# A change to a kernel

A Trainium2 kernel in Tile. Each change is traced through the code before it is run; then its result is given, and at the end why.

## The inputs

From the reference program:

~~~python
D_MODEL = 1024
BATCH = 1
SEQ = 512
DEPTH = 2
GRID_W = 64
CTX_LEN = 256
ROPE_THETA = 10000.0
NORM_EPS = 1e-6
NEG = -1e30
BRANCH_WIDTH = D_MODEL // 2
N_BRANCH = 3
A_HEAD = 64
A_HEADS = BRANCH_WIDTH // A_HEAD
A_DECAY_LORA = 64
A_ICLR_LORA = 64
A_GN_EPS = 64e-5
A_SHIFT_COLS = 3 * BRANCH_WIDTH + 2 * A_DECAY_LORA + 2 * A_ICLR_LORA
B_HEADS = 8
B_NOPE = 64
B_ROPE = 32
B_QK = B_NOPE + B_ROPE
B_V = BRANCH_WIDTH // B_HEADS
B_Q_LORA = 256
B_KV_LORA = 128
B_PROJ_COLS = B_Q_LORA + B_KV_LORA + B_ROPE
Q_BLOCK = 128
C_HEAD = 64
C_HEADS = BRANCH_WIDTH // C_HEAD
C_KV_HEADS = 2
C_GROUP = C_HEADS // C_KV_HEADS
C_KV_WIDTH = C_KV_HEADS * C_HEAD
C_PROJ_COLS = BRANCH_WIDTH + 2 * C_KV_WIDTH
WINDOW = 128
W_BLOCK = 128
N_IN = IN_CUTS[-1] + N_BRANCH * D_MODEL
kernel_name = "hybrid_rwkv7_mla_swa_diffusion_block"
_first_inputs = setup_inputs
_narrow_inputs = setup_inputs
~~~

The reference program's inputs, by name, type and shape:

~~~text
x: float32 [1, 512, 1024]
c: float32 [1, 1024]
ctx: float32 [1, 256, 1024]
c_ctx: float32 [1024]
ada_w: float32 [2, 1024, 3072]
ada_b: float32 [2, 3072]
norm_g: float32 [2, 1024]
w_in: float32 [2, 1024, 7584]
a_mu_prev: float32 [2, 1792]
a_mu_next: float32 [2, 1792]
a_w0: float32 [2, 2, 512]
a_w_up: float32 [2, 2, 64, 512]
a_a0: float32 [2, 2, 512]
a_a_up: float32 [2, 2, 64, 512]
a_k_k: float32 [2, 512]
a_k_a: float32 [2, 512]
a_r_k: float32 [2, 8, 64]
a_gn_g: float32 [2, 512]
a_gn_b: float32 [2, 512]
b_q_ln: float32 [2, 256]
b_kv_ln: float32 [2, 128]
b_w_uq: float32 [2, 256, 768]
b_w_ukv: float32 [2, 128, 1024]
b_qn_g: float32 [2, 96]
b_kn_g: float32 [2, 96]
c_qn_g: float32 [2, 64]
c_kn_g: float32 [2, 64]
c_sink: float32 [2, 8]
w_branch_out: float32 [2, 3, 512, 1024]
w_out: float32 [2, 1024, 1024]
~~~

## The kernel

This version passes the check below. Parts that the changes do not touch are left out, as marked.

~~~python
import math
from contextlib import ExitStack, contextmanager
from itertools import chain
import numpy as np
import concourse.bass as bass
import concourse.tile as tile
from concourse import mybir
F32 = mybir.dt.float32
F32R = mybir.dt.float32r
BF16 = mybir.dt.bfloat16
AF = mybir.ActivationFunctionType
ALU = mybir.AluOpType
AX = mybir.AxisListType
PSUM = bass.MemoryType.PSUM
DRAM = bass.MemoryType.DRAM
P = 128
T, NC, NL = 768, 256, 512
CTX, LAT = (0, NC), (NC, NL)
DM, KT = 1024, 8
NT = 60
T_R, T_K, T_V, T_WD, T_AD, T_GA = 0, 4, 8, 12, 13, 14
T_CQ, T_CKV, T_KR, T_GB, T_ZC, T_GC, T_ZG = 18, 20, 21, 22, 26, 32, 36
EPS, GN_EPS, NEG = 1e-6, 64e-5, -1e30
DECAY = math.exp(-0.5)
NCH = 12
GB, RB, CB = 2, 3, 2
FILL = (16, 40, (0, 1, 1))
NS, NG = 4, 3
PC = {}
_o = 0
for _n, _w in (("ada_b", 24), ("norm_g", 8), ("mup", 14), ("mun", 14), ("w0", 8), ("a0", 8), ("kk", 4),
               ("ka", 4), ("rk", 4), ("gng", 4), ("gnb", 4), ("qln", 2), ("kvln", 1)):
    PC[_n] = (_o, _w)
    _o += _w
NPP = _o
FC = {"bq": (0, 96), "bk": (96, 96), "cq": (192, 64), "ck": (256, 64), "sink": (320, 8)}
NFP = 328
CC = {}
_o = 0
for _n, _w in (("ident", 128), ("bones", 128), ("ones", 128), ("center", 128), ("ms", 64), ("mi", 64),
               ("sum4", 2), ("cosb", 128), ("sinb", 128), ("cosc", 256), ("sinc", 256)):
    CC[_n] = (_o, _w)
    _o += _w
NCST = _o
def build(tc, A, out, dbg=None):
    nc = tc.nc
    V, S, G, TE, DMA = nc.vector, nc.scalar, nc.gpsimd, nc.tensor, nc.sync
    WD = nc.scalar
    es = ExitStack()
    cpool = es.enter_context(tc.tile_pool(name="const", bufs=1))
    wpool = es.enter_context(tc.tile_pool(name="wts", bufs=2))
    spool = es.enter_context(tc.tile_pool(name="stage", bufs=2))
    gps = es.enter_context(tc.tile_pool(name="gps", bufs=2, space=PSUM))
    rps = es.enter_context(tc.tile_pool(name="rps", bufs=2, space=PSUM))
    dpool = es.enter_context(tc.tile_pool(name="scr", bufs=1, space=DRAM))
    bands = {}
    @contextmanager
    def band(b):
        keep, mine = tc.cur_priority, bands.get(b, b * 1000000)
        tc.cur_priority = mine
        yield
        bands[b] = tc.cur_priority
        tc.cur_priority = keep
    def mark(label):
        if dbg is not None:
            dbg.append((label, nc.next_id()))
    cst = cpool.tile([P, NCST], F32, name="cst")
    DMA.dma_start(cst, A["cst"])
    C = {n: cst[:, o:o + w] for n, (o, w) in CC.items()}
    ident, bones, ones = C["ident"], C["bones"], C["ones"]
    kbias = cpool.tile([P, 3], F32, name="kbias")
    V.memset(kbias[:, 0:1], EPS)
    V.memset(kbias[:, 1:2], GN_EPS)
    V.memset(kbias[:, 2:3], 10.0 * math.log(2.0))
    b_eps, b_gn, b_kk = kbias[:, 0:1], kbias[:, 1:2], kbias[:, 2:3]
    win = cpool.tile([P, 3, P], BF16, name="win")
    V.tensor_copy(win[:, 0], ident)
    G.memset(win[:, 1:3], 0.0)
    G.affine_select(win[:, 1], win[:, 1], [[1, P]], ALU.is_ge, NEG, base=0, channel_multiplier=-1)
    G.affine_select(win[:, 2], win[:, 2], [[-1, P]], ALU.is_ge, NEG, base=0, channel_multiplier=1)
    c2 = cpool.tile([P, KT, 2], F32, name="c2")
    DMA.dma_start(c2, A["c2"])
    sc2 = cpool.tile([P, KT, 2], F32, name="sc2")
    S.activation(sc2, c2, AF.Tanh, scale=0.5)
    V.scalar_tensor_tensor(sc2, sc2, 1.0, c2, ALU.add, ALU.mult)
    V.tensor_scalar(sc2, sc2, 0.5, None, ALU.mult)
    sc4 = cpool.tile([P, KT, 4], F32R, name="sc4")
    V.tensor_copy(sc4[:, :, 0:2], sc2)
    V.tensor_tensor(sc4[:, :, 2:4], sc2, sc4[:, :, 0:2].bitcast(F32), ALU.subtract)
    def scr(name, shape):
        return dpool.tile(shape, F32, name=name)
    th_zg = [scr(f"thzg{l}", [24, P, T]) for l in range(2)]
    m_d = [scr(f"md{l}", [8, P, T]) for l in range(2)]
    yg_d = [scr(f"ygd{l}", [12, P, T]) for l in range(2)]
    g_d = [scr(f"gd{l}", [12, P, T]) for l in range(2)]
    zb_d = [scr(f"zbd{l}", [10, P, T]) for l in range(2)]
    x_d = scr("xd", [P, KT, T])
    ar_d = [scr(f"ard{l}", [P, NCH, 2, 8, 64]) for l in range(2)]
    bk_d = [scr(f"bkd{l}", [P, NCH, 8, 2, 64]) for l in range(2)]
    v_d = [scr(f"vd{l}", [64, NCH, 2, 8, 64]) for l in range(2)]
    tt_d = [scr(f"ttd{l}", [P, 8, NCH, 64]) for l in range(2)]
    bv_d = [scr(f"bvd{l}", [4, P, T]) for l in range(2)]
    line = {"on": False, "last": None}
    def queued(i):
        if line["on"] and line["last"] is not None:
            tc.add_manual_dep(i.ins, line["last"].name, mybir.DependencyInfo(
                mybir.DependencyClass.NoSync, mybir.DependencyReason.DATA), reason="line")
        line["last"] = i.ins
    @contextmanager
    def in_line():
        line["on"] = True
        yield
        line["on"] = False
    def mm(o, l, r, start=True, stop=True, **kw):
        queued(TE.matmul(o, l, r, start=start, stop=stop, **kw))
    def transpose(o, i, idn):
        queued(TE.transpose(o, i, idn))
    def split_w(src, shape, tag, bufs=2, pool=wpool, fbufs=4, eng=G, queue=WD):
        w32 = pool.tile(shape, F32, tag=tag + "f", name=tag + "f", bufs=fbufs)
        queue.dma_start(w32.rearrange("p a f -> p (a f)") if len(shape) > len(src.shape) else w32, src)
        wh = pool.tile(shape, F32R, tag=tag + "h", name=tag + "h", bufs=bufs)
        wl = pool.tile(shape, F32R, tag=tag + "l", name=tag + "l", bufs=bufs)
        S.copy(wh, w32)
        eng.tensor_tensor(wl, w32, wh.bitcast(F32), ALU.subtract)
        return wh, wl
    SERVE = -1
    def gemm_steps(src, nk, xh, xl, segs, bank=None, side=iter(())):
        ps = [(rps.tile([P, 512], F32, tag=bank, name="gc", bufs=CB) if bank and n == 512 else
               gps.tile([P, 512], F32, tag="g", name="g", bufs=GB))[:, 0:n] for (s0, n) in segs]
        for k0 in range(0, nk, 4):
            with band(SERVE):
                wh, wl = split_w(src[:, k0:k0 + 4, :], [P, 4, P], "w")
            for k in range(k0, k0 + 4):
                for (s0, n), p in zip(segs, ps):
                    for a, (wt, xt) in enumerate(((wh, xh), (wh, xl), (wl, xh))):
                        mm(p, wt[:, k - k0, :], xt[:, k, s0:s0 + n], start=(k == 0 and a == 0),
                           stop=(k == nk - 1 and a == 2))
                yield
            for _ in zip(range(1 + k0 // 4), side):
                pass
        return ps
    def gemm(*a, **kw):
        g = gemm_steps(*a, **kw)
        while True:
            try:
                next(g)
            except StopIteration as e:
                return e.value
    def ada(l, pp, mod, parts, engs, pool=None):
        o, w = PC["ada_b"]
        opts = dict(pool=pool, fbufs=12, bufs=3, queue=DMA) if pool else {}
        def bank(shape, name):
            if pool:
                return rps.tile(shape, F32, tag="c", name=name, bufs=CB)
            return gps.tile(shape, F32, tag="m", name=name, bufs=1)
        for q in parts:
            ps = bank([4, 512], "modps")
            for k in range(KT):
                with band(SERVE):
                    wh, wl = split_w(A["ada_w"][l, q, k], [P, 4, P], "w", eng=engs[k % len(engs)], **opts)
                    for i, wt in enumerate((wh, wl)):
                        mm(ps, sc4[:, k, :], wt.rearrange("p a f -> p (a f)"), start=(k == 0 and i == 0),
                           stop=(k == KT - 1 and i == 1))
                yield
            row = spool.tile([P, T], F32, tag="st", name="row", bufs=2)[0:4]
            V.tensor_copy(row[:, 0:512], ps)
            pt = bank([P, 4, 2], "modpt")
            for i in range(4):
                mm(pt[:, i, :], row[:, i * P:(i + 1) * P], C["sum4"][0:4, :])
            f = slice(4 * q, 4 * q + 4)
            V.tensor_tensor(mod[:, f], pt, pp[:, o + 4 * q:o + 4 * q + 4].unsqueeze(2).to_broadcast([P, 4, 2]), ALU.add)
    def params(l):
        pp = cpool.tile([P, NPP], F32, tag="pp", name="pp", bufs=2)
        DMA.dma_start(pp, A["pp"][l])
        fp = cpool.tile([P, NFP], F32, tag="fp", name="fp", bufs=2)
        DMA.dma_start(fp, A["fp"][l])
        D = {n: pp[:, o:o + w] for n, (o, w) in PC.items()}
        der = cpool.tile([P, 14 + 8 + 8 + 4 + 4], F32, tag="der", name="der", bufs=2)
        c0 = der[:, 0:14]
        V.tensor_tensor(c0, D["mup"], D["mun"], ALU.add)
        V.tensor_scalar(c0, c0, -1.0, 1.0, ALU.mult, ALU.add)
        V.tensor_scalar(der[:, 14:22], D["w0"], 0.5, None, ALU.mult)
        V.tensor_scalar(der[:, 22:30], D["a0"], 0.5, None, ALU.mult)
        V.tensor_scalar(der[:, 30:34], D["ka"], 0.5, None, ALU.mult)
        V.tensor_scalar(der[:, 34:38], D["ka"], -0.5, 1.0, ALU.mult, ALU.add)
        D.update(c0=c0, w0h=der[:, 14:22], a0h=der[:, 22:30], ka1=der[:, 30:34], ka0=der[:, 34:38])
        F = {n: fp[:, o:o + w] for n, (o, w) in FC.items()}
        return pp, D, F
    def psum_bcast(cols, tag="r"):
        return rps.tile([P, cols], F32, tag=tag, name="pr", bufs=RB)
    def head(l, xs, D, mod, hh, hl, more=iter(())):
        gs = cpool.tile([P, KT, 2], F32, tag="gs", name="gs", bufs=2)
        with tc.tile_pool(name="headp", bufs=2) as hp:
            acc = hp.tile([P, T], F32, name="acc", bufs=1)
            for k in range(KT):
                if k == 0:
                    S.activation(acc, xs[:, k, :], AF.Square)
                else:
                    sq = hp.tile([P, T], F32, tag="sq", name="sq")
                    S.activation(sq, xs[:, k, :], AF.Square)
                    (G if l == 0 else V).tensor_tensor(acc, acc, sq, ALU.add)
            rs = hp.tile([P, T], F32, name="rs", bufs=1)
# ... lines 203 to 207 left out
            for k in range(KT):
# ... lines 209 to 214 left out
                t = hp.tile([P, T], F32, tag="ht", name="ht")
# ... lines 216 to 221 left out
    EV, OD, ALL = slice(0, 64), slice(64, 128), slice(0, P)
    halves = (EV, OD)
    BOTH = (LAT, CTX)
    def nat(ap, d, s0, n, rows=ALL):
        if d == 0:
            return ap[rows, s0:s0 + n]
        return ap[rows, s0 + n - 1:(s0 - 1 if s0 else None):-1]
    def nat3(ap, d, s0, n, rows=ALL):
        return nat(ap, d, s0, n, rows).rearrange("p (c t) -> p c t", t=64)
    def zphase(l, D, hh, hl, last, DL):
        W = A["w_in"][l]
        segs_r = (LAT,) if last else BOTH
        def shifted(j, dst, segs):
            c0, mp, mn = D["c0"][:, j:j + 1], D["mup"][:, j:j + 1], D["mun"][:, j:j + 1]
            for (s0, n), p in zip(segs, gemm(W[j], KT, hh, hl, segs, "c")):
                S.activation(dst[:, s0:s0 + n], p, AF.Copy, scale=c0)
                V.scalar_tensor_tensor(dst[:, s0 + 1:s0 + n], p[:, 0:n - 1], mp, dst[:, s0 + 1:s0 + n],
                                       ALU.mult, ALU.add)
                V.scalar_tensor_tensor(dst[:, s0:s0 + n - 1], p[:, 1:n], mn, dst[:, s0:s0 + n - 1],
                                       ALU.mult, ALU.add)
        with tc.tile_pool(name="zp", bufs=1, reuse_waits="tile") as rp:
            def big(name, shape=None, bufs=1):
                return rp.tile(shape or [P, T], F32, tag=name, name=name, bufs=bufs)
            def tmp():
                return rp.tile([P, T], F32, tag="t3", name="t3", bufs=8)
# ... lines 247 to 264 left out
            for p in range(4):
                def c1(n, j=p):
                    return D[n][:, j:j + 1]
# ... lines 268 to 277 left out
                for d, src in enumerate((vT, vr)):
                    vt = tmp().rearrange("p (b c) -> p b c", c=P)
                    for (s0, n) in BOTH:
                        b0, nb = s0 // P, n // P
                        ps = rps.tile([P, nb, P], F32, tag="r", name="vps", bufs=RB)
# ... lines 283 to 285 left out
                    for h in range(2):
                        for par in range(2):
                            DMA.dma_start(v_d[l][:, h:NCH:2, par, 2 * p + d, :],
                                          vt[64 * h:64 * h + 64, :, 64 * par:64 * par + 64])
                ks = big("ks")
                for d in range(2):
# ... lines 292 to 299 left out
                    V.tensor_tensor_scan(cum, chunk, th, 0.0, ALU.mult, ALU.add)
                    Ep = big("Ep", [P, NCH, 65], 2)
                    G.memset(Ep[:, :, 0:1], 1.0)
                    cum3 = cum.rearrange("p (c t) -> p c t", t=64)
                    S.activation(Ep[:, :, 1:65], cum3, AF.Exp, scale=-DECAY)
                    V.tensor_copy(DL[:, :, 2 * p + d], Ep[:, :, 64])
                    Em = big("Em", [P, NCH, 64])
                    S.activation(Em, cum3, AF.Exp, scale=DECAY)
                    tha = tmp()
# ... lines 309 to 316 left out
                    at, rt = tmp(), tmp()
                    bk = big("bk", [P, NCH, 2, 64])
                    for (s0, n) in BOTH:
                        c, sl = slice(s0 // 64, (s0 + n) // 64), slice(s0, s0 + n)
                        V.tensor_tensor(at[:, sl].rearrange("p (c t) -> p c t", t=64), nat3(kkn, d, s0, n),
                                        Ep[:, c, 0:64], ALU.mult)
                        if (s0, n) in segs_r:
                            V.tensor_tensor(rt[:, sl].rearrange("p (c t) -> p c t", t=64), nat3(rT, d, s0, n),
                                            Ep[:, c, 1:65], ALU.mult)
                        V.scalar_tensor_tensor(bk[:, c, 0, :], nat3(tha, d, s0, n), -0.5, Em[:, c, :],
                                               ALU.mult, ALU.mult)
                        V.tensor_tensor(bk[:, c, 1, :], nat3(kd, d, s0, n), Em[:, c, :], ALU.mult)
                    pd = 2 * p + d
                    rc0 = segs_r[-1][0] // 64
                    at3, rt3 = (x.rearrange("p (c t) -> p c t", t=64) for x in (at, rt))
                    for par, rows in enumerate(halves):
                        DMA.dma_start(ar_d[l][rows, :, par, pd, :], at3[rows])
                        DMA.dma_start(ar_d[l][rows, rc0:NCH, 1 - par, pd, :], rt3[rows, rc0:NCH])
                    DMA.dma_start(bk_d[l][EV, :, pd], bk[EV])
                    for i in range(2):
                        DMA.dma_start(bk_d[l][OD, :, pd, 1 - i, :], bk[OD, :, i, :])
                    tt = tmp().rearrange("p (c t) -> p c t", t=64)
                    for (s0, n) in BOTH:
                        c0, c1_ = s0 // 64, (s0 + n) // 64
                        ps = psum_bcast(n)
                        for c in range(c0, c1_):
                            for rows in halves:
                                mm(ps[rows, 64 * (c - c0):64 * (c - c0) + 64], bk[rows, c, 0, :],
                                   at[rows, 64 * c:64 * c + 64])
                        S.copy(tt[:, c0:c1_], ps)
                    DMA.dma_start(tt_d[l][:, pd], tt)
                    if d:
                        G.tensor_tensor(ks, ks, kd, ALU.add)
                for (s0, n) in segs_r:
                    sl = slice(s0, s0 + n)
                    V.scalar_tensor_tensor(ks[:, sl], rT[:, sl], c1("rk"), ks[:, sl], ALU.mult, ALU.mult)
                    ps = psum_bcast(n)
                    mm(ps, bones, ks[:, sl])
                    V.tensor_tensor(ks[:, sl], ps, vT[:, sl], ALU.mult)
                    DMA.dma_start(bv_d[l][p][:, sl], ks[:, sl])
    def rwkv(l, D, last, DL, B, pace, zlast):
        segs_r = (LAT,) if last else BOTH
        with tc.tile_pool(name="rw", bufs=1, reuse_waits="tile") as rp:
            yo = rp.tile([P, 4, T], F32, name="yo")
            st = {"seen": set(), "S": None}
            parts, YB = {}, {}
            def scores(i):
                if i < NCH:
                    parts[i] = yield from rwkv_scores(l, last, rp, i)
            def invert(g):
                if g < NG:
                    YB[g] = rp.tile([P, 32, 64], F32, tag="YB", name="YB", bufs=2)
                    yield from rwkv_inverse(l, rp, g, YB[g])
            def rest(*gens):
                for g in gens:
                    for _ in g:
                        pass
            with band(B + 1):
                rest(scores(0), scores(1), invert(0))
            with band(B + 4), tc.issue_after(zlast):
                pace(FILL[1])
            with band(B + 1), in_line():
                ahead = iter(())
                for i in range(NCH):
                    if i % NS == 0:
                        rest(ahead)
                        ahead = invert(i // NS + 1)
                    nxt = scores(i + 2)
                    step = rwkv_step(l, last, i, yo, st, DL, rp, parts.pop(i), YB[i // NS])
                    for n in FILL[2]:
                        next(step, None)
                        next(nxt, None)
                        if i % NS == NS - 1:
                            next(ahead, None)
                        pace(n)
                    rest(step, nxt)
                    if i % NS < NS - 1:
                        next(ahead, None)
                mark('rwO'+str(l))
                readout(l, D, rp, yo, segs_r)
    def readout(l, D, rp, yo, segs):
        var = [rp.tile([P, 2, T], F32, tag="AR", name="var", bufs=4) for _ in range(2)]
        for (s0, n) in segs:
            sl = slice(s0, s0 + n)
            for p in range(4):
                y = yo[:, p, sl]
                ps = psum_bcast(n)
                mm(ps, C["center"], y)
                S.copy(y, ps)
                sq = rp.tile([P, 512], F32, tag="Rs", name="sq", bufs=1)[:, 0:n]
                S.activation(sq, y, AF.Square)
                ps = psum_bcast(n)
                mm(ps, bones, sq)
                V.tensor_scalar(var[p // 2][:, p % 2, sl], ps, 1.0 / 64, None, ALU.mult)
        sl = slice(segs[-1][0], T)
        for v in var:
            S.activation(v[:, :, sl], v[:, :, sl], AF.Ln, bias=b_gn)
        for v in var:
            S.activation(v[:, :, sl], v[:, :, sl], AF.Exp, scale=-0.5)
        for p in range(4):
            for (s0, n) in segs:
                sl = slice(s0, s0 + n)
                ro = rp.tile([P, 2, 512], F32, tag="UV", name="ro", bufs=4)
                bv, gt = ro[:, 0, 0:n], ro[:, 1, 0:n]
                y = yo[:, p, sl]
                DMA.dma_start(bv, bv_d[l][p][:, sl])
                DMA.dma_start(gt, g_d[l][p][:, sl])
                V.scalar_tensor_tensor(y, y, D["gng"][:, p:p + 1], var[p // 2][:, p % 2, sl], ALU.mult, ALU.mult)
                V.scalar_tensor_tensor(y, y, D["gnb"][:, p:p + 1], bv, ALU.add, ALU.add)
                V.scalar_tensor_tensor(y, gt, 0.5, y, ALU.mult, ALU.mult)
                DMA.dma_start(yg_d[l][p][:, sl], y)
    def rwkv_scores(l, last, rp, i):
        mark('rwS'+str(l))
        has_r = i >= 4 or not last
        AR = rp.tile([P, 3, 8, 64], F32, tag="AR", name="AR", bufs=4)
        BK = rp.tile([P, 8, 2, 64], F32, tag="BK", name="BK", bufs=3)
        UV = rp.tile([P, 2, 8, 64], F32, tag="UV", name="UV", bufs=4)
        DMA.dma_start(BK, bk_d[l][:, i])
        if has_r:
            DMA.dma_start(AR[EV, 0:2], ar_d[l][EV, i])
            DMA.dma_start(AR[OD, 1:3], ar_d[l][OD, i])
        else:
            DMA.dma_start(AR[EV, 0], ar_d[l][EV, i, 0])
            DMA.dma_start(AR[OD, 2], ar_d[l][OD, i, 1])
        DMA.dma_start(UV[OD, 0], v_d[l][:, i, 0])
        DMA.dma_start(UV[EV, 1], v_d[l][:, i, 1])
        def msk(m, rows):
            a = C[m][rows].unsqueeze(1)
            return a.to_broadcast([a.shape[0], 4, 64])
        TR = rp.tile([P, 8, 2, 64], F32, tag="TR", name="TR", bufs=3)
        BKs = rp.tile([P, 2, 8, 64], F32, tag="BKs", name="BKs", bufs=2)
        for q in range(2):
            pds = slice(4 * q, 4 * q + 4)
            pss = [rps.tile([P, 4, P], F32, tag="r", name="scps", bufs=RB) for _ in range(2)]
# ... lines 451 to 457 left out
            for par, rows in enumerate(halves):
                ps, oth, a0 = pss[par], halves[1 - par], 64 * par
                V.tensor_tensor(AR[oth, 2 * par, pds, :], ps[oth, :, a0:a0 + 64], msk("ms", oth), ALU.mult)
                if has_r:
                    V.tensor_tensor(TR[:, pds, par, :], ps[:, :, 64 - a0:128 - a0], msk("mi", ALL), ALU.mult)
            yield
            mark('rwS'+str(l))
        pss = [rps.tile([P, 8, 64], F32, tag="r", name="bkp", bufs=RB) for _ in range(2)]
        for pd in range(8):
# ... lines 467 to 471 left out
    def rwkv_inverse(l, rp, g, YB):
        mark('rwI'+str(l))
        TT = rp.tile([P, 8, NS, 64], F32, tag="TT", name="TT")
        cs = slice(g * NS, (g + 1) * NS)
# ... lines 476 to 478 left out
        inv = rp.tile([P, 1536], F32, tag="inv", name="inv")
        MB, tmp = inv[:, 0:1024], inv[:, 1024:1536]
        YK = YB[:, :, 32:64]
# ... lines 482 to 488 left out
        for j in range(30, 0, -1):
# ... lines 490 to 494 left out
            if j in (22, 12):
                yield
                mark('rwI'+str(l))
        V.transpose(YB[:, :, 0:32].rearrange("p n j -> p j n"), YK)
        mark('rwL'+str(l))
        V.transpose(MB.rearrange("p (n j) -> p n j", j=32), YB[:, :, 0:32])
        for b0 in (32, 96):
            S.copy(YB[b0:b0 + 32, :, 32:64], YB[b0:b0 + 32, :, 0:32])
        X13 = MB.rearrange("p (n j) -> p n j", j=32)
        yield
        mark('rwL'+str(l))
        for n0 in range(0, 32, 16):
            zp = rps.tile([P, 16, 32], F32, tag="r", name="zp", bufs=RB)
# ... lines 508 to 511 left out
            S.copy(z3, zp)
            yield
            mark('rwL'+str(l))
            yp = rps.tile([P, 16, 32], F32, tag="r", name="yp", bufs=RB)
            for n in range(16):
# ... lines 517 to 522 left out
    def rwkv_step(l, last, i, yo, st, DL, rp, parts, YB):
        mark('rwC'+str(l))
        AR, UV, TR, BKs = parts
        has_r = i >= 4 or not last
        if i == 0:
            for par, rows in enumerate(halves):
                G.memset(UV[rows, par], 0.0)
        else:
            S.copy(UV[EV, 0, :, :], st["S"][EV])
            V.tensor_copy(UV[OD, 1, :, :], st["S"][OD])
        S0 = st["S"]
        Rp = rps.tile([P, 8, 64], F32, tag="c", name="Rp", bufs=CB)
        for pd in range(8):
            for par, rows in enumerate(halves):
                mm(Rp[rows, pd, :], AR[:, 2 * par, pd, :], UV[:, par, pd, :])
        Rs = rp.tile([P, 8, 64], F32, tag="Rs", name="Rs", bufs=1)
        S.copy(Rs, Rp)
        yield
        mark('rwC'+str(l))
        Up = rps.tile([P, 8, 64], F32, tag="c", name="Up", bufs=CB)
        for pd in range(8):
            for rows in halves:
                mm(Up[rows, pd, :], YB[rows, NS * pd + i % NS, :], Rs[rows, pd, :])
        S.copy(UV[EV, 0, :, :], Up[EV])
        V.tensor_copy(UV[OD, 1, :, :], Up[OD])
        yield
        mark('rwC'+str(l))
        So = rp.tile([P, 8, 64], F32, tag="So", name="So", bufs=2)
        if i < NCH - 1:
            Sp = rps.tile([P, 8, 64], F32, tag="c", name="Sp", bufs=CB)
            for pd in range(8):
                for par, rows in enumerate(halves):
                    mm(Sp[rows, pd, :], BKs[:, par, pd, :], UV[:, par, pd, :])
            dl = DL[:, i, :].unsqueeze(2).to_broadcast([P, 8, 64])
            if i > 0:
                V.tensor_tensor(So, S0, Sp, ALU.add)
                V.tensor_tensor(So, So, dl, ALU.mult)
            else:
                V.tensor_tensor(So, Sp, dl, ALU.mult)
        st["S"] = So
        if has_r:
            Yp = rps.tile([P, 8, 64], F32, tag="r", name="Yp", bufs=RB)
            for pd in range(8):
                if i > 0:
                    for par, rows in enumerate(halves):
                        mm(Yp[rows, pd, :], S0[rows, pd, :], AR[rows, 1, pd, :], start=(pd == 0),
                           stop=False, skip_group_check=True)
            for pd in range(8):
                for par, rows in enumerate(halves):
                    mm(Yp[rows, pd, :], UV[:, par, pd, :], TR[:, pd, par, :], start=(i == 0 and pd == 0),
                       stop=True, skip_group_check=True)
            for d in range(2):
                t0 = i * 64 if d == 0 else ((3 - i) * 64 if i < 4 else (15 - i) * 64)
                o_ = yo[:, :, t0:t0 + 64] if d == 0 else yo[:, :, t0 + 63:(t0 - 1 if t0 else None):-1]
                if t0 in st["seen"]:
                    V.tensor_tensor(o_, o_, Yp[:, d:8:2, :], ALU.add)
                else:
                    S.copy(o_, Yp[:, d:8:2, :])
                    st["seen"].add(t0)
    def proj(l, hh, hl, j, dst, segs, kind, side):
        t = spool.tile([P, T], F32, tag="st", name="st", bufs=2)
        ps = yield from gemm_steps(A["w_in"][l][j], KT, hh, hl, segs, None, side)
        with band(SERVE):
            for (s0, n), p in zip(segs, ps):
                sl = slice(s0, s0 + n)
                if kind == "raw":
                    S.copy(t[:, sl], p)
                else:
                    S.activation(t[:, sl], p, AF.Tanh, scale=0.5)
                    if kind == "silu":
                        V.scalar_tensor_tensor(t[:, sl], t[:, sl], 1.0, p, ALU.add, ALU.mult)
            s0 = segs[-1][0]
            DMA.dma_start(dst[:, s0:T], t[:, s0:T])
    def gate_out(l, slot, y, segs):
        for (s0, n) in segs:
            g = spool.tile([P, 512], F32, tag="gt", name="gt", bufs=2)
            DMA.dma_start(g[:, 0:n], g_d[l][slot][:, s0:s0 + n])
            V.scalar_tensor_tensor(g[:, 0:n], g[:, 0:n], 0.5, y[:, s0:s0 + n], ALU.mult, ALU.mult)
            DMA.dma_start(yg_d[l][slot][:, s0:s0 + n], g[:, 0:n])
    def gated(*a):
        gate_out(*a)
        yield
    def bc_h(ap, nh, w):
        return ap.unsqueeze(1).to_broadcast([P, nh, w])
    def rope(ap, x, cos, sin, cols):
        n, w = x.shape[1:]
        t1 = ap.tile([P, cols], F32, tag="rp1", name="rp1", bufs=2)[:, 0:n * w]
        t2 = ap.tile([P, cols], F32, tag="rp2", name="rp2", bufs=2)[:, 0:n * w]
        def halves_of(a):
            return a.rearrange("p n (a b i) -> p n a b i", a=2, b=2)
        V.tensor_tensor(t1.rearrange("p (n f) -> p n f", f=w), x, cos, ALU.mult)
        a2, x5, s5 = (halves_of(a) for a in (t2.rearrange("p (n f) -> p n f", f=w), x, sin))
        for b in range(2):
            V.tensor_tensor(a2[:, :, :, b], x5[:, :, :, 1 - b], s5[:, :, :, b], ALU.mult)
        V.tensor_tensor(x, t1.rearrange("p (n f) -> p n f", f=w), t2.rearrange("p (n f) -> p n f", f=w), ALU.add)
    def rsqrt_small(ap, x, scale):
        S.activation(x, x, AF.Ln, bias=b_eps, scale=scale)
        S.activation(x, x, AF.Exp, scale=-0.5)
# ... lines 621 to 639 left out
    def max_tile(last):
        if last:
            return gps.tile([P, 512], F32, tag="g", name="mps", bufs=GB)
        return rps.tile([P, 512], F32, tag="r", name="mps", bufs=RB)
    def row_max(ps, mx):
        V.tensor_reduce(mx, ps, AX.X, ALU.max)
    def max_rows(mx, r0, nt, row, out, eng):
        rows = slice(r0, r0 + nt)
        ps = rps.tile([P, P], F32, tag="c", name="mxp", bufs=CB)
        mm(ps[rows], mx, ident)
        V.tensor_scalar(row[rows], ps[rows], -1.0, None, ALU.mult)
        eng.tensor_tensor(out.rearrange("p (t q) -> p t q", q=P),
                        row[rows].bitcast(F32).unsqueeze(1).to_broadcast([nt, nt, P]),
                        ident[rows, rows].unsqueeze(2).to_broadcast([nt, nt, P]), ALU.mult)
    def probs(ap, st, n, scale, acc, first, bufs, eng=V):
        hi = ap.tile([P, 512], F32R, tag="ph", name="ph", bufs=bufs)[:, 0:n]
        lo = ap.tile([P, 512], F32R, tag="pl", name="pl", bufs=bufs)[:, 0:n]
        e = acc if first else ap.tile([P, 512], F32, tag="pe", name="pe", bufs=bufs)[:, 0:n]
        S.activation(e, st, AF.Exp, scale=scale)
        S.copy(hi, e)
        eng.tensor_tensor(lo, e, hi.bitcast(F32), ALU.subtract)
        if not first:
            G.tensor_tensor(acc, acc, e, ALU.add)
        return hi, lo
    def normalise(ap, yps, acc, n, y, extra=()):
        h = n // 2
        tb = ap.tile([P, 256], F32, tag="tb", name="tb", bufs=2)[:, 0:h]
# ... lines 667 to 670 left out
        V.tensor_tensor(tb[hi], tb[hi], yps[hi, h:n], ALU.add)
        yield
        sps = rps.tile([P, 256], F32, tag="c", name="sps", bufs=CB)[:, 0:h]
        for a, c0 in ((lo, 0), (hi, h)):
# ... lines 675 to 678 left out
        rec = ap.tile([P, 256], F32, tag="rec", name="rec", bufs=2)[:, 0:h]
# ... lines 680 to 682 left out
    def value_sums(n):
        if n == 512:
            return gps.tile([P, 512], F32, tag="m", name="yps", bufs=1)
        return rps.tile([P, 512], F32, tag="c", name="ypc", bufs=CB)[:, 0:n]
    def mla(l, D, F, last, filler):
# ... lines 688 to 690 left out
        with tc.tile_pool(name="mla", bufs=1, reuse_waits="tile") as ap:
            qt = ap.tile([P, 6 - tq0, 8, 96], F32, name="qt")
            kt = ap.tile([P, 6, 8, 96], F32, name="kt")
            vh = ap.tile([P, 6, 8, 2, 64], F32R, name="vh")
            with tc.tile_pool(name="mlap", bufs=1, reuse_waits="tile") as pp:
                krt = pp.tile([P, 6, 32], F32, name="krt")
                cqh = pp.tile([P, 3, T], F32R, name="cqh")
                cql = pp.tile([P, 3, T], F32R, name="cql")
                rawt = pp.tile([P, 3, T], F32, name="rawt")
                krr = pp.tile([32, T], F32, name="krr")
# ... lines 701 to 704 left out
                ps = rps.tile([P, 6, 32], F32, tag="r", name="krp", bufs=RB)
# ... lines 706 to 712 left out
                rs = pp.tile([P, 2 * T], F32, name="rs")
                for (o, s0, n, j0, nj, g) in srcs:
                    ps = psum_bcast(n)
                    for j in range(nj):
                        sqr = pp.tile([P, 512], F32, tag="sqs", name="sqr", bufs=2)
# ... lines 718 to 730 left out
                skr = pp.tile([P, 6], F32, name="skr")
                sq = pp.tile([P, 512], F32, tag="sqs", name="sqs", bufs=2)
# ... lines 733 to 735 left out
                ss = pp.tile([P, 2, 6, 8], F32, name="ss")
# ... lines 737 to 742 left out
            with tc.tile_pool(name="mlah", bufs=1, reuse_waits="tile") as hp:
                mla_heads(l, last, hp, qt, kt, vh, scale, tq0, filler)
    def mla_project(l, F, ap, g, cqh, cql, krt, skr, qt, kt, vh, ss, tq0):
# ... lines 746 to 748 left out
        for t in range(6):
            ts_ = slice(t * P, (t + 1) * P)
            if t >= tq0:
                ps = rps.tile([P, 384], F32, tag="r", name="qps", bufs=RB)
# ... lines 753 to 757 left out
                sq = ap.tile([P, 512], F32, tag="sqs", name="sqs", bufs=2)
# ... lines 759 to 761 left out
            ps = rps.tile([P, 512], F32, tag="c", name="kvps", bufs=CB)
            for n_, (a, w) in enumerate(((cqh, wkh), (cqh, wkl), (cql, wkh))):
                mm(ps, a[:, 2, ts_], w, start=(n_ == 0), stop=(n_ == 2))
            sq = ap.tile([P, 512], F32, tag="sqs", name="sqs", bufs=2)
# ... lines 766 to 788 left out
    def mla_heads(l, last, ap, qt, kt, vh, scale, tq0, filler):
        nt = 6 - tq0
        xr = slice(96, 96 + nt)
        segs = (LAT,) if last else (LAT, CTX)
        bufs = 4 if last else 3
        khs = [ap.tile([P, T], F32R, name=f"kh{i}") for i in range(2)]
        qhs = [ap.tile([P, T], F32R, name=f"qh{i}") for i in range(2)]
# ... lines 796 to 798 left out
        def prepare(hd):
            kh, qh = khs[hd % 2], qhs[hd % 2]
            kl = ap.tile([96, T], F32R, tag="kl", name="kl", bufs=2)
            ql = ap.tile([96, T], F32R, tag="ql", name="ql", bufs=2)
            for x, xh, xl, t0 in ((kt, kh, kl, 0), (qt, qh, ql, tq0)):
                for ta, tb in ((0, 2), (2, 6)):
                    if ta < t0:
                        continue
                    ps = rps.tile([96, (tb - ta) * P], F32, tag="c", name="trp", bufs=CB)
# ... lines 808 to 811 left out
                    V.tensor_tensor(xl[:, sl], ps, xh[0:96, sl].bitcast(F32), ALU.subtract)
            yield
            mx = ap.tile([P, 2, 6], F32, tag="mx", name="mx", bufs=2)
            for t in range(tq0, 6):
# ... lines 816 to 819 left out
                if t in (3, 5):
                    yield
            V.tensor_tensor(mx[:, 0, 2:6], mx[:, 0, 2:6], mx[:, 1, 2:6], ALU.max)
            row = ap.tile([P, P], F32R, tag="row", name="row", bufs=2)
            max_rows(mx[:, 0, tq0:6], 96, nt, row, qh[xr, tq0 * P:T], G if last else V)
            heads[hd] = kh, kl, qh, ql
        def attend(hd):
            kh, kl, qh, ql = heads[hd]
            par = hd % 2
            if par == 0:
                ys[hd // 2] = ap.tile([P, T], F32, tag="y", name="ymla", bufs=2)
            y = ys[hd // 2]
            acc = ap.tile([P, T], F32, tag="acc", name="acc", bufs=2)
            sums = {}
            def values(k, s0, n, hi, lo, nk):
                if k == 0:
                    sums[s0] = value_sums(n)
                for pt in (hi, lo):
                    mm(sums[s0], vh[:, k, hd].rearrange("p s f -> p (s f)"), pt, start=(k == 0 and pt is hi),
                       stop=(k == nk - 1 and pt is lo))
                if k == nk - 1:
                    later.append(normalise(ap, sums[s0], acc[:, s0:s0 + n], n, y[64 * par:64 * par + 64, s0:s0 + n]))
                    next(later[-1])
            late = []
            for k in range(6):
                ks = slice(k * P, (k + 1) * P)
                for (s0, n) in segs:
# ... lines 847 to 849 left out
                    st = rps.tile([P, 512], F32, tag="r", name="stp", bufs=RB)[:, 0:n]
# ... lines 851 to 854 left out
                    while len(late) > bufs - 2:
                        values(*late.pop(0))
                yield
            for a in late:
                values(*a)
# ... lines 860 to 862 left out
    def gqa(l, D, F, last, filler):
# ... lines 864 to 866 left out
        with tc.tile_pool(name="gqa", bufs=1, reuse_waits="tile") as ap:
            KA = ap.tile([P, 2, T], F32R, name="KA")
            QA = ap.tile([P, 8, T], F32R, name="QA")
            KB = ap.tile([P, 2, 2, T], F32R, name="KB")
            QB = ap.tile([P, 8, T], F32R, name="QB")
            vh = ap.tile([P, 6, 2, 2, 64], F32R, name="vh")
            sink8 = ap.tile([P, 8], F32, name="sink8")
            V.tensor_scalar(sink8, F["sink"], 1.0 / scale, None, ALU.mult)
            with tc.tile_pool(name="gqap", bufs=1, reuse_waits="tile") as pp:
                gqa_prepare(l, F, last, pp, KA, KB, QA, QB, vh, tq0)
            with tc.tile_pool(name="gqah", bufs=1, reuse_waits="tile") as hp:
                gqa_heads(l, F, last, hp, KA, KB, QA, QB, vh, sink8, scale, tq0, filler)
    def gqa_prepare(l, F, last, ap, KA, KB, QA, QB, vh, tq0):
        for kv in range(2):
            S.copy(KA[64:64 + 6 - tq0, kv], ones[64:64 + 6 - tq0, 0:1].to_broadcast([6 - tq0, T]))
        raw = ap.tile([P, 6, T], F32, name="raw")
# ... lines 883 to 885 left out
        qt = ap.tile([P, 6, 8, 64], F32, name="qt")
        kt = ap.tile([P, 6, 2, 64], F32, name="kt")
        ss = ap.tile([P, 6, 10], F32, name="ss")
# ... lines 889 to 891 left out
        for t in range(6):
            ts_ = slice(t * P, (t + 1) * P)
            if t >= tq0:
                ps = rps.tile([P, 512], F32, tag="r", name="qps", bufs=RB)
# ... lines 896 to 898 left out
                sq = ap.tile([P, 512], F32, tag="sqs", name="sqs", bufs=2)
# ... lines 900 to 902 left out
            ps = rps.tile([P, 256], F32, tag="c", name="kps", bufs=CB)
# ... lines 904 to 907 left out
            sq = ap.tile([P, 512], F32, tag="sqs", name="sqs", bufs=2)
# ... lines 909 to 924 left out
        for ta, tb in ((0, 2), (2, 6)):
            sl = slice(ta * P, tb * P)
            ps = rps.tile([P, (tb - ta) * P], F32, tag="r", name="ktp", bufs=RB)
# ... lines 928 to 939 left out
            for pr in range(4):
                ps = rps.tile([P, (tb - ta) * P], F32, tag="r", name="qtp", bufs=RB)
# ... lines 942 to 951 left out
    def gqa_heads(l, F, last, ap, KA, KB, QA, QB, vh, sink8, scale, tq0, filler):
        nt = 6 - tq0
        xr = slice(64, 64 + nt)
        segs = (LAT,) if last else (LAT, CTX)
        ys, sinks, later = {}, {}, []
        bufs = 4
        def prepare(hd):
            kv = hd // 4
            mx = ap.tile([P, 2, 6], F32, tag="mx", name="mx", bufs=2)
            for t in range(tq0, 6):
# ... lines 962 to 971 left out
                if t in (3, 5):
                    yield
            V.tensor_tensor(mx[:, 0, 2:6], mx[:, 0, 2:6], mx[:, 1, 2:6], ALU.max)
            V.tensor_scalar(mx[:, 0, tq0:6], mx[:, 0, tq0:6], sink8[:, hd:hd + 1], None, ALU.max)
            row = ap.tile([P, P], F32R, tag="row", name="row", bufs=2)
            max_rows(mx[:, 0, tq0:6], 64, nt, row, QA[xr, hd, tq0 * P:T], G if last else V)
            er = ap.tile([P, P], F32, tag="er", name="er", bufs=2)
            S.activation(er[xr], row[xr].bitcast(F32), AF.Exp, bias=F["sink"][xr, hd:hd + 1], scale=scale)
            sinks[hd] = er
        def attend(hd):
            kv, par = hd // 4, hd % 2
            if par == 0:
                ys[hd // 2] = ap.tile([P, T], F32, tag="y", name="ygqa", bufs=2)
            y = ys[hd // 2]
            acc = ap.tile([P, T], F32, tag="acc", name="acc", bufs=2)
            sums = {}
            def values(k, g0, s0, n, hi, lo, nk):
                if k == 0:
                    sums[g0] = value_sums(n)
                o = sums[g0][:, s0 - g0:s0 - g0 + n]
                for pt in (hi, lo):
                    mm(o, vh[:, k, kv].rearrange("p s f -> p (s f)"), pt, start=(k == 0 and pt is hi),
                       stop=(k == nk - 1 and pt is lo), skip_group_check=True)
                if k == nk - 1:
                    g1 = NC if g0 == 0 else T
                    later.append(normalise(ap, sums[g0], acc[:, g0:g1], g1 - g0, y[64 * par:64 * par + 64, g0:g1],
                                           share(sinks[hd], g0, g1)))
                    next(later[-1])
            def share(er, g0, g1):
                return [(t * P - g0, ident[xr, xr.start + t - tq0:xr.start + t - tq0 + 1].to_broadcast([nt, 64]), er[xr])
                        for t in range(g0 // P, g1 // P)]
            late = []
            for k in range(6):
                ks = slice(k * P, (k + 1) * P)
                for (g0, n) in segs:
# ... lines 1007 to 1010 left out
                    st = rps.tile([P, 512], F32, tag="r", name="stp", bufs=RB)[:, 0:n]
# ... lines 1012 to 1020 left out
                    while len(late) > bufs - 2:
                        values(*late.pop(0))
                yield
            for a in late:
                values(*a)
# ... lines 1026 to 1028 left out
    def branch(l, n_, tp, segs, bank, put):
        yh = tp.tile([P, 4, T], F32R, tag="yh", name="yh", bufs=1)
        yl = tp.tile([P, 4, T], F32R, tag="yl", name="yl", bufs=1)
        with band(SERVE):
            for j in range(4):
                for (s0, n) in segs:
                    sl = slice(s0, s0 + n)
                    yt = tp.tile([P, 512], F32, tag="ygt", name="ygt", bufs=4)
# ... lines 1037 to 1039 left out
        for j in range(8):
            yield
            ps = gemm(A["w_bo"][l, n_, j], 4, yh, yl, segs, bank)
            with band(SERVE):
                for (s0, n), p_ in zip(segs, ps):
                    th = tp.tile([P, 512], F32, tag="zt", name="zt", bufs=5)[:, 0:n]
                    DMA.dma_start(th, th_zg[l][8 * n_ + j][:, s0:s0 + n])
                    V.scalar_tensor_tensor(th, th, 1.0, p_, ALU.add, ALU.mult)
                    put(j, s0, n, th)
    def early(l, n_, tp, segs):
        def put(j, s0, n, t):
            if n_:
                m0 = tp.tile([P, 512], F32, tag="m0", name="m0", bufs=3)[:, 0:n]
                DMA.dma_start(m0, m_d[l][j][:, s0:s0 + n])
                G.tensor_tensor(t, t, m0, ALU.add)
            DMA.dma_start(m_d[l][j][:, s0:s0 + n], t)
        return branch(l, n_, tp, segs, None, put)
    def tail(l, mod, last, xs):
        segs = (LAT,) if last else (LAT, CTX)
        with tc.tile_pool(name="tailp", bufs=1, reuse_waits="tile") as tp:
            gh = tp.tile([P, 24, 2], F32, name="gh")
            V.tensor_scalar(gh, mod, 0.5, None, ALU.mult)
            mh = tp.tile([P, KT, T], F32R, name="mh")
            ml = tp.tile([P, KT, T], F32R, name="ml")
            def put(j, s0, n, t):
                sl = slice(s0, s0 + n)
                m0 = tp.tile([P, 512], F32, tag="m0", name="m0", bufs=3)[:, 0:n]
                DMA.dma_start(m0, m_d[l][j][:, sl])
                V.tensor_tensor(t, t, m0, ALU.add)
                S.copy(mh[:, j, sl], t)
                V.tensor_tensor(ml[:, j, sl], t, mh[:, j, sl].bitcast(F32), ALU.subtract)
# ... lines 1071 to 1073 left out
            for j in range(8):
                ps = gemm(A["w_out"][l, j], 8, mh, ml, segs, "c")
                for (s0, n), p_ in zip(segs, ps):
                    sl = slice(s0, s0 + n)
                    xo = tp.tile([P, 512], F32, tag="zt", name="xo", bufs=5)
                    DMA.dma_start(xo[:, 0:n], xsrc[:, j, sl])
                    i = 0 if s0 == LAT[0] else 1
                    dst = xs[:, j, sl] if not last else xo[:, 0:n]
                    V.scalar_tensor_tensor(dst, p_, gh[:, 16 + j, i:i + 1], xo[:, 0:n], ALU.mult, ALU.add)
                    if last:
                        DMA.dma_start(out[:, j, :], dst)
                    else:
                        DMA.dma_start(x_d[:, j, sl], dst)
    xctx = ExitStack()
    xp = xctx.enter_context(tc.tile_pool(name="xs", bufs=1, side="right"))
    xs = xp.tile([P, KT, T], F32, name="xs")
    actx = ExitStack()
    apool = actx.enter_context(tc.tile_pool(name="ada", bufs=1, side="right", reuse_waits="tile"))
    pars = [params(l) for l in range(2)]
    mods = [cpool.tile([P, 24, 2], F32, name=f"mod{l}") for l in range(2)]
    mark('ada0')
    def first_mods():
        for i, qs in enumerate(((0, 2), (1, 3))):
            for n_, _ in enumerate(ada(0, pars[0][0], mods[0], qs, ((V,), (G, V))[i], apool)):
                if i == 0 and n_ % 2:
                    DMA.dma_start(xs[:, n_ // 2, :], A["xT"][:, n_ // 2, :])
            if i == 0:
                yield
            yield
    more = first_mods()
    next(more)
    side = chain(ada(0, pars[0][0], mods[0], range(4, 6), (G,)), ada(1, pars[1][0], mods[1], range(6), (G,)))
    for l in range(2):
        last = l == 1
        mod = mods[l]
        pp, D, F = pars[l]
        segs = (LAT,) if last else BOTH
        B = 10 * l
        hctx = ExitStack()
        hpool = hctx.enter_context(tc.tile_pool(name="h", bufs=1))
        hh = hpool.tile([P, KT, T], F32R, name="hh")
        hl = hpool.tile([P, KT, T], F32R, name="hl")
        DL = cpool.tile([P, NCH, 8], F32, tag="DL", name="DL")
        def fill(j, dst, sg, kind):
            for _ in proj(l, hh, hl, j, dst, sg, kind, side):
                pass
        with band(B):
            mark(f'head{l}')
            head(l, xs, D, mod, hh, hl, more)
            actx.close()
            xctx.close()
            mark(f'zph{l}')
            zphase(l, D, hh, hl, last, DL)
        def tiles():
            todo = [(T_CQ + j, zb_d[l][j], (LAT,) if last and j < 2 else BOTH, "raw") for j in range(3)]
            todo.append((T_KR, zb_d[l][3], BOTH, "raw"))
            todo += [(T_GA + j, g_d[l][j], segs, "silu") for j in range(4)]
            todo += [(T_GB + j, g_d[l][4 + j], segs, "silu") for j in range(4)]
            todo += [(T_ZC + j, zb_d[l][4 + j], (LAT,) if last and j < 4 else BOTH, "raw") for j in range(6)]
            todo += [(T_GC + j, g_d[l][8 + j], segs, "silu") for j in range(4)]
            for a in todo:
                yield from proj(l, hh, hl, *a, side)
        steps = tiles()
        def pace(n):
            mark(f'gt{l}')
            for _ in zip(range(n), steps):
                pass
        zlast = line["last"]
        with band(B + 4):
            pace(FILL[0])
        rwkv(l, D, last, DL, B, pace, zlast)
        with band(B + 4), tc.issue_after(line["last"]):
            pace(999)
        def gates():
            with band(B + 4):
                for j in range(24):
                    mark(f'zg{l}')
                    fill(T_ZG + j, th_zg[l][j], segs, "tanh")
        bctx = ExitStack()
        def later(n_):
            g = early(l, n_, bp, segs)
            with band(B + 4):
                next(g)
            for _ in range(8):
                yield
                with band(B + 4):
                    mark(f'bo{l}')
                    next(g, None)
                mark(('mla', 'gqa')[n_] + str(l))
        def merge_pool():
            hctx.close()
            return bctx.enter_context(tc.tile_pool(name="bo", bufs=1, reuse_waits="tile"))
        fillers = [iter(()), iter(())]
        if last:
            gates()
            bp = merge_pool()
            fillers = [later(0), later(1)]
        with band(B + 3):
            mark(f'mla{l}')
            mla(l, D, F, last, fillers[0])
            mark(f'gqa{l}')
            if last:
                for _ in fillers[0]:
                    pass
                for _ in range(9):
                    next(fillers[1], None)
            gqa(l, D, F, last, fillers[1])
        if not last:
            gates()
            bp = merge_pool()
            for n_ in range(2):
                for _ in later(n_):
                    pass
        else:
            for _ in chain(*fillers):
                pass
        bctx.close()
        with band(B + 5):
            if not last:
                xctx = ExitStack()
                xp = xctx.enter_context(tc.tile_pool(name="xs", bufs=1, side="right"))
                xs = xp.tile([P, KT, T], F32, name="xs")
            mark(f'tail{l}')
            tail(l, mod, last, xs)
    es.close()
def constants():
    f = np.float32
    cst = np.zeros((P, NCST), f)
    def put(n, a):
        o, w = CC[n]
        cst[:, o:o + w] = a
    i = np.arange(P)
# ... lines 1206 to 1216 left out
    col = np.tile(np.arange(64), rows).astype(f)
# ... lines 1218 to 1227 left out
def layout(x, c, ctx, c_ctx, ada_w, ada_b, norm_g, w_in, a_mu_prev, a_mu_next, a_w0, a_w_up, a_a0, a_a_up,
# ... lines 1229 to 1231 left out
    def ktiles(w):
        *b, K, Fd = w.shape
        n = len(b)
        w = w.reshape(*b, K // P, P, Fd // P, P)
        return con(w.transpose(*range(n), n + 2, n + 1, n, n + 3))
    def cols(a):
        return a.reshape(a.shape[0], -1, P).transpose(0, 2, 1)
# ... lines 1239 to 1246 left out
    L = 2
# ... lines 1248 to 1261 left out
def kernel(**inputs):
    import concourse.bacc as bacc
    from concourse.bass_utils import run_bass_kernel_spmd
    arrays = layout(**{k: np.asarray(v) for k, v in inputs.items()})
    nc = bacc.Bacc("TRN2", target_bir_lowering=False, num_devices=1)
    A = {n: nc.dram_tensor(n, a.shape, mybir.dt.from_np(a.dtype), kind="ExternalInput").ap() for n, a in arrays.items()}
    out = nc.dram_tensor("out", (P, KT, NL), F32, kind="ExternalOutput").ap()
    with tile.TileContext(nc) as tc:
        build(tc, A, out)
    r = run_bass_kernel_spmd(nc, [arrays], core_ids=[0])
    o = r.results[0]["out"]
    return np.ascontiguousarray(o.transpose(1, 0, 2).reshape(DM, NL).T.reshape(1, NL, DM))
~~~

## The check

Each version is built for the chip and then run in the instruction-level simulator with its race detector on. The run must end, and the outputs must be finite and agree with the reference within bounds. A version can fail by a data race, a semaphore race, a deadlock, NaN or inf, wrong values, a read of memory that it has not written, or a refusal by the build. The simulator fills memory that was never written with NaN and refuses most reads of bytes that still belong to an earlier tile. Tile gives a tile its slot at its first write; tiles of one tag take their slots in the order in which the code first writes them, while other ready work may be reordered; a deadlock over slots is found when the kernel is built.

## Change 1, to the kernel above

~~~diff
--- before.py
+++ after.py
@@ -24,7 +24,7 @@
 DECAY = math.exp(-0.5)
 NCH = 12
 GB, RB, CB = 2, 3, 2
-FILL = (16, 40, (0, 1, 1))
+FILL = ((48, 40, (2, 2, 2)), (72, 64, (2,2,2)))
 NS, NG = 4, 3
 PC = {}
 _o = 0
@@ -374,7 +374,7 @@
             with band(B + 1):
                 rest(scores(0), scores(1), invert(0))
             with band(B + 4), tc.issue_after(zlast):
-                pace(FILL[1])
+                pace(FILL[l][1])
             with band(B + 1), in_line():
                 ahead = iter(())
                 for i in range(NCH):
@@ -383,7 +383,7 @@
                         ahead = invert(i // NS + 1)
                     nxt = scores(i + 2)
                     step = rwkv_step(l, last, i, yo, st, DL, rp, parts.pop(i), YB[i // NS])
-                    for n in FILL[2]:
+                    for n in FILL[l][2]:
                         next(step, None)
                         next(nxt, None)
                         if i % NS == NS - 1:
@@ -1131,6 +1131,7 @@
             todo += [(T_GB + j, g_d[l][4 + j], segs, "silu") for j in range(4)]
             todo += [(T_ZC + j, zb_d[l][4 + j], (LAT,) if last and j < 4 else BOTH, "raw") for j in range(6)]
             todo += [(T_GC + j, g_d[l][8 + j], segs, "silu") for j in range(4)]
+            todo += [(T_ZG + j, th_zg[l][j], segs, "tanh") for j in range(24)]
             for a in todo:
                 yield from proj(l, hh, hl, *a, side)
         steps = tiles()
@@ -1140,15 +1141,13 @@
                 pass
         zlast = line["last"]
         with band(B + 4):
-            pace(FILL[0])
+            pace(FILL[l][0])
         rwkv(l, D, last, DL, B, pace, zlast)
         with band(B + 4), tc.issue_after(line["last"]):
-            pace(999)
+            pace(22 * 8 - sum(FILL[l][:2]) - NCH * sum(FILL[l][2]))
         def gates():
             with band(B + 4):
-                for j in range(24):
-                    mark(f'zg{l}')
-                    fill(T_ZG + j, th_zg[l][j], segs, "tanh")
+                pace(999)
         bctx = ExitStack()
         def later(n_):
             g = early(l, n_, bp, segs)
~~~

### Trace

1. The diff, in order.
 - `FILL` becomes one triple per layer: layer 0 `(48, 40, (2, 2, 2))`, layer 1 `(72, 64, (2,2,2))`.
 - In `rwkv`, `pace(FILL[l][1])` and `FILL[l][2]` alter how many projection steps are traced before and inside the scan. They touch gps tag "g", spool tag "st", wpool tag "w" and, through `side`, gps tag "m".
 - In `tiles()`, 24 `T_ZG` entries writing `th_zg[l][j]` are appended to `todo`.
 - The loop body's first fill becomes `pace(FILL[l][0])`.
 - `pace(999)` after `rwkv` becomes `pace(22 * 8 - sum(FILL[l][:2]) - NCH * sum(FILL[l][2]))`.
 - `gates()` now runs `pace(999)` in place of 24 calls to `fill`.

2. Indexing of `FILL`. All four uses carry `[l]`, and `rwkv(l, D, last, ...)` has `l` as a parameter. `sum(FILL[l][:2])` adds two integers: 88 for layer 0 and 136 for layer 1. No old use of `FILL[0]` or `FILL[1]` as a bare integer remains in the printed lines. This is sound.

3. Yields per projection. `proj` does `ps = yield from gemm_steps(...)` with `nk` = KT = 8. In `gemm_steps` the `yield` stands inside `for k in range(k0, k0 + 4)`, after the matmuls of that k. The yields come at k = 0..7, so there are 8 per projection whatever the number of segments. The last yield comes after the k = 7 matmuls but before the k0 = 4 side loop, before `return ps`, and before the drain in `proj`.

4. The count of old entries is 3 (CQ, CKV) + 1 (KR) + 4 (GA) + 4 (GB) + 6 (ZC) + 4 (GC) = 22, which matches `22 * 8` = 176. Entry 22 is `T_GC + 3`, with destination `g_d[l][11]`.

5. Layer 0 by hand. `pace(48)` ends at yield 48. `pace(FILL[0][1])` ends at 88. The scan has 12 trips of 2+2+2: trip 0 ends at 94, trip 5 at 124, trip 11 at 160. The final argument is 176 - 88 - 72 = 16, ending at 176. `pace` is `for _ in zip(range(n), steps)`. `zip` asks `range` first and stops when it is exhausted, without pulling `steps` again. The generator is therefore suspended at yield 176 exactly, which is k = 7 of entry 22.

6. What is untraced at that point? Entry 22 still owes `S.activation(t[:, sl], p, AF.Tanh, scale=0.5)`, the "silu" `V.scalar_tensor_tensor`, and `DMA.dma_start(dst[:, s0:T], t[:, s0:T])` into `g_d[0][11]`. Entries 1 to 21 are drained, since resuming for the first yield of the next entry runs the previous drain. The old `pace(999)` exhausted the generator, so it always drained entry 22 here.

7. When is the drain traced? The only later pull of `steps` is `pace(999)` inside `gates()`. For layer 0 the order is `mla(...)`, `gqa(...)`, then `if not last: gates()`. So the write of `g_d[0][11]` is traced after all of `gqa`.

8. Who reads `g_d[0][11]`? `gate_out` has `DMA.dma_start(g[:, 0:n], g_d[l][slot][:, s0:s0 + n])` and then writes `yg_d[l][slot]`. `readout` serves slots 0..3 only (`g_d[l][p]`, p < 4). The gate blocks 4 + j and 8 + j belong to the second and third branches, and `gate_out` is the only printed routine that writes those slots of `yg_d`. The exact call lines in `mla_heads` and `gqa_heads` are left out. The `T_GC` gate has no use other than the GQA output, however, and `gqa` must finish its four head pairs before `tail` consumes the third branch.

9. Could Tile still order the write first? Dependencies come from the access history of traced instructions. With the read traced before the write, the edge is write-after-read, so the write waits for the read. No earlier instruction in layer 0 writes slot 11 of `g_d[0]`. is narrowed: The DRAM tile `gd0` comes from `dpool` with bufs=1 and its own name, so the build has no missing slot to refuse. The `gate_out` read of slot 11 therefore takes bytes never written. This is a failure on every schedule.

10. Does the half-finished entry also block a slot, so that the build stops first? Side pulls: each entry pulls 1 + 2 = 3. Before suspension there are 21 × 3 + 1 = 64 pulls, and `side` has (2 + 6) × 8 = 64 yields. The last `ada` part is thus suspended after its k = 7 matmuls, with `modps` in the single "m" slot and `V.tensor_copy(row[:, 0:512], ps)` untraced until `gates()`.

11. Layer 0's `value_sums(512)` wants "m" for `yps`. Its first write waits for the release of `modps`, whose last reader is that copy, traced later. The copy needs an "st" slot for `row`. The earlier "st" tiles are drained, and in the tag's order `row` precedes entry 22's `t`. The copy depends on nothing in `mla`, it is outside `in_line()`, and ready work may move ahead of blocked work, so it can run. `pt`, also tag "m", comes after every `yps` in code order, and no `yps` depends on it. No cycle appears; the cost is delay.

12. PSUM tag "g" in the same window: entry 22's two banks (GB = 2) have their last reads traced only after `mla` and `gqa`. With `last` false, `max_tile` takes rps "r", and `value_sums` takes gps "m" or rps "c". No printed layer 0 line between asks for "g".

13. Layer 1. 72 + 64 + 72 = 208, and the argument is 176 - 208 = -32, so `range(-32)` is empty and nothing is pulled. 208 is past 176, so entry 22 drained when entry 23 began. Entry 26 is suspended at k = 7, and `gates()` runs at once, before `mla`, since `if last: gates()` precedes it. This layer is sound.

14. `gates()` length. Layer 0 leaves the drain plus 24 × 8 = 192 yields, and 192 < 999, so the generator is exhausted and all of `th_zg` is written before `later` and `branch` read it. `hctx.close()` in `merge_pool` follows, so `hh` and `hl` outlive these matmuls.

15. Forecast. Slots and indices hold, and layer 1 is complete. The certain fault is the stop at exactly 176 yields in layer 0: the drain of `T_GC + 3` is traced after `gqa` has read `g_d[0][11]`. The read meets never-written memory. With the NaN fill it would also surface as NaN downstream, so a report as NaN is the nearest alternative, but the unwritten read comes first.

Verdict before the run: it reads memory that it has not written, or goes out of bounds (chance of passing: 4 in 100).

### Result

The version produced NaN or inf.

~~~text
NonfiniteError: gd0_102 has 65536 nan elements, 100%
~~~

## Trying a fix

Steps 5 to 9 found this fault: `gd0` in the message is `g_d[0]`, and 65536 is 128 x 512, one whole LAT read of slot 11. The repair must trace entry 22's drain before `mla`; pull 177 does so without reordering `todo`.

~~~diff
--- before.py
+++ after.py
@@ -1145,5 +1145,5 @@
         rwkv(l, D, last, DL, B, pace, zlast)
         with band(B + 4), tc.issue_after(line["last"]):
-            pace(22 * 8 - sum(FILL[l][:2]) - NCH * sum(FILL[l][2]))
+            pace(22 * 8 + 1 - sum(FILL[l][:2]) - NCH * sum(FILL[l][2]))
         def gates():
             with band(B + 4):
~~~

Layer 0 now makes 17 pulls and ends at 177: entry 22 is drained into slot 11, its two side pulls finish the last `ada` part, and entry 23 stops after k = 0. That entry's two "g" banks and one "w" pair have their last uses traced only after attention. The banks were already left open in the failing version; the weights are the new risk, and their later matmuls wait on nothing in attention. Layer 1 gets -31, still empty. Chance of passing: 88 in 100.

The patched version passed the check.

The pass confirms that pull 177 puts the slot 11 write ahead of its read and that the open entry 23 causes no deadlock; the patched version was not run on a chip. The patch cures the fault. It does not stop cleanly between entries: in layer 0 the first k of `T_ZG` is traced before attention, with the rest left to `gates()`. Two points of the try need correcting. The drain has to be traced only before the read of slot 11 in `gqa`; before `mla` is one place that does this. And entry 22 makes one more side pull, not two: that pull runs the rest of the last `ada` part and exhausts `side`, so `zip` stops there. The printed code shows no other such place to mend.

## Why change 1 failed

A generator's yield count does not say that its last item is finished: what stands after the counted yield is traced at the next pull. Tile orders accesses as traced, so a write traced after its reader follows that read. Before the change, `pace(999)` straight after `rwkv` exhausted the generator.

A chip would be harmed too: by the code, the gate would come from whatever that DRAM held (not run).

The trace in hindsight. The forecast named the right fault, but its verdict expected a report of an unwritten read; the check reported NaN, which step 15 named as the nearest alternative, in the gate scratch itself and not downstream. Steps 5 to 8 decided it.

Step 8 rested on left-out call lines of `gate_out`; the NaN there bears out the read. The failing version got through the build, so the suspended `modps` in steps 10 and 11 made no deadlock. In the patched version entry 22's last side pull comes before attention, so that tile no longer stays open across it. Step 2 miscounts: the new code uses `FILL` five times on four lines, and all five carry `[l]`, so its conclusion stands. Step 13 was not settled by the failing run; the patched version passed with layer 1's count still negative.

To carry over. When a generator is paced by a yield count in place of exhaustion, check what the body still owes after its last counted yield. Find whether any reader is traced before the next pull.
